# A change to a kernel

A Trainium2 kernel in raw Bass for eight cores. Each change is traced through the code before it is run; then its result is given, and at the end why.

## The inputs

From the reference program:

~~~python
D_MODEL = 1024
BATCH = 8
SEQ = 2048
DEPTH = 4
CHUNK = 64
D_MIX = D_MODEL
D_MLSTM = D_MIX // 2
D_POOL = D_MIX - D_MLSTM
N_MLSTM_HEADS = 4
HEAD_DIM = D_MLSTM // N_MLSTM_HEADS
POOL_WINDOWS = (2, 4, 8, 16)
N_POOL_GROUPS = len(POOL_WINDOWS)
POOL_GROUP_DIM = D_POOL // N_POOL_GROUPS
CONV_WIDTH = 4
D_FF = 4 * D_MODEL
OFF_Q = 0
OFF_K = OFF_Q + D_MLSTM
OFF_V = OFF_K + D_MLSTM
OFF_G = OFF_V + D_MLSTM
OFF_O = OFF_G + 2 * N_MLSTM_HEADS
OFF_P = OFF_O + D_MLSTM
D_IN = OFF_P + D_POOL
ALPHA = (2.0 * DEPTH) ** 0.25
BETA = (8.0 * DEPTH) ** -0.25
LN_EPS = 1e-5
def setup_inputs(seed: int = 0) -> dict:
    key = jax.random.key(seed)
    ks = jax.random.split(key, 16)
    L = DEPTH
    nrm = jax.random.normal
    x = nrm(ks[0], (BATCH, SEQ, D_MODEL), jnp.float32)
    w_in = nrm(ks[1], (L, D_MODEL, D_IN), jnp.float32) * D_MODEL ** -0.5
    b_i = 0.1 * nrm(ks[2], (L, N_MLSTM_HEADS), jnp.float32)
    b_f = jnp.linspace(3.0, 6.0, N_MLSTM_HEADS, dtype=jnp.float32)[None] + 0.1 * nrm(ks[3], (L, N_MLSTM_HEADS), jnp.float32)
    b_gate = jnp.concatenate([b_i, b_f], axis=-1)
    w_conv = nrm(ks[4], (L, CONV_WIDTH, 2 * D_MLSTM), jnp.float32) * CONV_WIDTH ** -0.5
    hn_g = 1.0 + 0.02 * nrm(ks[5], (L, D_MLSTM), jnp.float32)
    w_pool = nrm(ks[6], (L, N_POOL_GROUPS, POOL_GROUP_DIM, POOL_GROUP_DIM), jnp.float32) * POOL_GROUP_DIM ** -0.5
    pool_scale = 1.0 + 0.02 * nrm(ks[7], (L, D_POOL), jnp.float32)
    w_out = nrm(ks[8], (L, D_MIX, D_MODEL), jnp.float32) * (D_MIX ** -0.5) * BETA
    ln1_g = 1.0 + 0.02 * nrm(ks[9], (L, D_MODEL), jnp.float32)
    ln1_b = 0.02 * nrm(ks[10], (L, D_MODEL), jnp.float32)
    w_ff1 = nrm(ks[11], (L, D_MODEL, D_FF), jnp.float32) * D_MODEL ** -0.5
    w_ff2 = nrm(ks[12], (L, D_FF, D_MODEL), jnp.float32) * (D_FF ** -0.5) * BETA
    ln2_g = 1.0 + 0.02 * nrm(ks[13], (L, D_MODEL), jnp.float32)
    ln2_b = 0.02 * nrm(ks[14], (L, D_MODEL), jnp.float32)
    return {"x": x, "w_in": w_in, "b_gate": b_gate, "w_conv": w_conv, "hn_g": hn_g,
            "w_pool": w_pool, "pool_scale": pool_scale, "w_out": w_out,
            "ln1_g": ln1_g, "ln1_b": ln1_b, "w_ff1": w_ff1, "w_ff2": w_ff2,
            "ln2_g": ln2_g, "ln2_b": ln2_b}
~~~

## The kernel

This version passes the check below. Parts that the changes do not touch are left out, as marked.

~~~python
import math
from collections import namedtuple
from contextlib import ExitStack
import numpy as np
import concourse.bass as bass
import concourse.mybir as mybir
from concourse.bass_utils import run_bass_kernel_spmd
F32 = mybir.dt.float32
BF16 = mybir.dt.bfloat16
AF = mybir.ActivationFunctionType
ALU = mybir.AluOpType
AX = mybir.AxisListType
S = 2048
D = 1024
DIN = 2568
DFF = 4096
NSEG = 4
SEG = 512
ALPHA = (2.0 * 4) ** 0.25
LN_EPS = 1e-5
LNK = math.log(128.0 ** -0.5)
FRING = 3
MRING = 2
FBANKS = (0, 1, 2, 3, 4, 5, 6, 7)
MBANKS = (0, 1, 2, 3, 4, 5, 6, 7)
LEAD = 2.5
CALM = 1.0
LATE = 4.0
DMA_US = 7.5
DMA_LAT = 3.0
DVE_FROM = 1
ROWS_US = 7.0
GT_AT = (1, 2, 4)
X_AT = (6.0, 46.0, 56.0, 66.0)
X_STEP = 2.6
M_AT = (15.0, 20.0, 32.0, 38.0, 26.0)
Step = namedtuple("Step", "kind l s i b banks sq")
Want = namedtuple("Want", "kind l s i b")
def blocks(L):
    out = [(0, (0,)), (0, (1,)), (0, (2, 3))]
    for l in range(1, L):
        out += [(l, (0, 1)), (l, (2, 3))]
    return out
def mixer_stream(l, s):
    w = []
    def add(*kinds):
        for kind, i in kinds:
            w.append(Want(kind, l, s, i, -1))
    first = (l, s) == (0, 0)
    add(("gate", 0), ("o", 0), ("o", 1), ("o", 2), ("o", 3), ("proj", 0), ("proj", 1), ("gt0", 0))
    for t in range(8):
        if 0 < t < 7:
            add(("proj", t + 1))
        if l < DVE_FROM:
            add(("conv", t))
        else:
            add(("dconv", t), ("silu", t))
        if t in GT_AT:
            add(("gt%d" % (GT_AT.index(t) + 1), 0))
        if first and t % 2 == 0:
            add(("pool", t // 2))
        if first and t % 2 == 1:
            add(("pmap", t // 2))
    add(("ktr", 0), ("v", 0), ("s", 0))
    if not first:
        add(("pool", 0))
    for c in range(4):
        if c < 3:
            add(("ktr", c + 1), ("v", c + 1))
        add(("oo", c), ("dc", c))
        if c:
            add(("ht", c - 1))
        if c < 3:
            add(("s", c + 1))
            if not first:
                add(("pool", c + 1))
        add(("hn", c))
        if not first:
            add(("pmap", c))
    add(("outp", 0), ("outp", 1), ("outp", 2), ("ht", 3))
    add(*(("outp", c) for c in range(3, 8)))
    return w
def norm_stream(which, l, s, last):
    w = []
    for c in range(4):
        if which == 0:
            w += [Want("cast0", l, s, c, -1), Want("tr0", l, s, c, -1)]
            continue
        if c == 0:
            w.append(Want("lns%d" % which, l, s, 0, -1))
        if c < 3:
            w.append(Want("lns%d" % which, l, s, c + 1, -1))
        w.append(Want("lna%d" % which, l, s, c, -2 if last else -1))
        if not last:
            w.append(Want("tr%d" % which, l, s, c, -1))
    return w
# ... lines 97 to 111 left out
N_BANKS = {"dconv": 0, "silu": 0, "gt2": 2, "oo": 2, "dc": 2, "gt0": 0, "hn": 0, "cast0": 0, "lns1": 0, "lna1": 0, "lns2": 0, "lna2": 0}
U = 0.2157
PE_US = {"gate": 8 * U, "o": 8 * U, "pool": 8 * U, "proj": 8 * U, "v": 8 * U, "outp": 8 * U, "f1": 8 * U, "f2": 8 * U, "conv": 4 * U,
         "pmap": U, "gt1": 0.13, "gt2": 0.34, "gt3": 0.22, "ktr": 0.22, "s": 0.22, "oo": 0.45, "dc": 0.24, "ht": 0.22, "tr0": 0.45, "tr1": 0.45, "tr2": 0.45}
SEM = 0.12
def parts(x):
# ... lines 118 to 120 left out
    if k == "o":
        return [("ACT", 1.9 if i == 0 else 0.6, ["PE"], 1)]
# ... lines 123 to 134 left out
    if k == "proj" and l >= DVE_FROM:
# ... lines 136 to 141 left out
    if k == "proj":
        return [("POOL", 2.9, [("conv", l, s, i - 2, "PE")] if i >= 2 else [], 0),
# ... lines 144 to 170 left out
    if k == "cast0":
        n = s * 4 + i - 2
        return [("DVE", 1.1, [("tr0", 0, n // 4, n % 4, "PE")] if n >= 0 else [], 0)]
# ... lines 174 to 178 left out
def needs(x):
    k, l, s, i = x.kind, x.l, x.s, x.i
    if k == "gate":
        return [("tr2", l - 1, s, 3, "ACT") if l else ("tr0", 0, s, 3, "ACT")]
    if k == "gt1":
        return [("gt0", l, s, 0, "DVE")]
    if k == "gt2":
        return [("gt1", l, s, 0, "ACT")]
    if k == "gt3":
        return [("gt2", l, s, 0, "ACT")]
    if k == "pmap":
        return [("pool", l, s, i, "DVE")]
    if k == "conv":
        return [("proj", l, s, i, "ACT"), ("proj", l, s, i, "DG")]
    if k in ("ktr", "s"):
        return [("conv" if l < DVE_FROM else "silu", l, s, 7, "ACT")]
    if k == "oo":
        return [("s", l, s, i, "DVE"), ("v", l, s, i, "DVE"), ("dc", l, s, i - 1, "ACT") if i else ("gt2", l, s, 0, "ACT")]
    if k == "dc":
        return [("ktr", l, s, i, "ACT"), ("v", l, s, i, "DVE")]
    if k == "ht":
        return [("hn", l, s, i, "ACT")]
    if k == "outp":
        return [("ht", l, s, i % 4, "DVE"), ("pmap", l, s, 3, "ACT")]
    if k == "tr0":
        return [("cast0", l, s, i, "DVE")]
    if k in ("tr1", "tr2"):
        return [("lna" + k[2], l, s, i, "ACT")]
    if k == "f1":
        return [("tr1", l, s, 3, "ACT")]
    if k == "f2":
        return [("f1", l, s, (i[0], j), "SQ") for j in range(8)]
    return []
M_LAST = (("o", 3), ("proj", 3), ("proj", 7), ("pool", 3), ("v", 3), ("outp", 3), ("outp", 7))
M_FIRST = {("o", 0): 0, ("proj", 0): 1, ("proj", 4): 2, ("v", 0): 3, ("pool", 0): 4, ("outp", 0): 5, ("outp", 4): 6}
def x_at(x):
    return X_AT[x.s] + (X_STEP * x.i if x.s == 0 else 0.0)
def m_slot(i):
    if i < 5:
        return (("m", 0), ("m", 1), ("f", 0), ("f", 2), ("f", 1))[i]
    return "m", (i + 1) % MRING
def m_use(i):
    return 0 if i < 5 else (i - 5) // MRING + 1
def m_next(x):
    return "f" if (x.l, x.s) == (0, 0) and (x.kind, x.i) in (("proj", 7), ("v", 3), ("pool", 3)) else "m"
def f_last(x, segs):
    if x.s != segs[-1]:
        return False
    return (x.kind == "f1" and x.i[1] in (3, 7)) or (x.kind == "f2" and x.i[2] == 3)
def schedule(L):
    blks = blocks(L)
    norm1, norm2, mixer, mlp = [], [], [], []
    for s in range(NSEG):
        norm1 += norm_stream(0, 0, s, False)
    order = [(l, s) for l in range(L) for s in range(NSEG)]
# ... lines 234 to 236 left out
    per_seg = len(mixer) // len(order)
# ... lines 238 to 245 left out
    after = {}
# ... lines 247 to 252 left out
    free = dict.fromkeys(("PE", "ACT", "DVE", "POOL", "SP", "DMA"), 0.0)
    bank_free = [0.0] * 8
# ... lines 255 to 258 left out
    idle = 0.0
    def need_time(deps):
        t = 0.0
        for d in deps:
            if d not in end:
                return None
            t = max(t, end[d] + SEM)
        return t
    def banks_of(n, x):
        pool = FBANKS if n == "mlp" else MBANKS
        return sorted(pool, key=lambda bk: (bank_free[bk], bk))[:N_BANKS.get(x.kind, 1)]
    def start_of(n, x):
        if x.kind in PE_US:
# ... lines 272 to 288 left out
        deps = []
# ... lines 290 to 296 left out
        if t is not None and x.kind in ("lna1", "lna2") and rows not in (None, (x.kind, x.l)):
# ... lines 298 to 306 left out
        at = {n: start_of(n, x) for n, x in heads}
# ... lines 308 to 324 left out
        banks = []
# ... lines 326 to 329 left out
        if x.kind in PE_US:
# ... lines 331 to 347 left out
        for eng, us, deps, frees in parts(x):
# ... lines 349 to 377 left out
    def __init__(self, eng):
        self.eng = eng
        self.seen = {}
    def wait_ge(self, sem, value):
        if value > 0 and self.seen.get(id(sem), 0) < value:
            self.eng.wait_ge(sem, value)
            self.seen[id(sem)] = value
def build(depth=4):
    L = depth
    nc = bass.Bass("TRN2", target_bir_lowering=False)
    x_d = nc.dram_tensor("x", [S, D], F32, kind="ExternalInput").ap()
    w_in_d = nc.dram_tensor("w_in", [L, D, DIN], F32, kind="ExternalInput").ap()
    b_gate_d = nc.dram_tensor("b_gate", [L, 8], F32, kind="ExternalInput").ap()
    w_conv_d = nc.dram_tensor("w_conv", [L, 4, D], F32, kind="ExternalInput").ap()
    hn_g_d = nc.dram_tensor("hn_g", [L, 512], F32, kind="ExternalInput").ap()
    w_pool_d = nc.dram_tensor("w_pool", [L, 4, 128, 128], F32, kind="ExternalInput").ap()
    pool_scale_d = nc.dram_tensor("pool_scale", [L, 512], F32, kind="ExternalInput").ap()
    w_out_d = nc.dram_tensor("w_out", [L, D, D], F32, kind="ExternalInput").ap()
    ln_d = [nc.dram_tensor(n, [L, D], F32, kind="ExternalInput").ap() for n in ("ln1_g", "ln1_b", "ln2_g", "ln2_b")]
    w_ff1_d = nc.dram_tensor("w_ff1", [L, D, DFF], F32, kind="ExternalInput").ap()
    w_ff2_d = nc.dram_tensor("w_ff2", [L, DFF, D], F32, kind="ExternalInput").ap()
    y_d = nc.dram_tensor("y", [S, D], F32, kind="ExternalOutput").ap()
    gscr_d = nc.dram_tensor("gscr", [L, NSEG, 8, SEG], F32, kind="Internal").ap()
# ... lines 401 to 408 left out
        if st.kind in ("lna1", "lna2"):
# ... lines 410 to 419 left out
    with ExitStack() as es:
        def sb(name, shape, dt):
            return es.enter_context(nc.sbuf_tensor(name, shape, dt))
        def sem(name):
            return es.enter_context(nc.semaphore(name))
        XF = sb("XF", [128, 16, D], F32)
        XB = sb("XB", [128, 8, S], BF16)
        H = sb("H", [128, 8, 1024], BF16)
        FR = [sb(f"FR{i}", [128, 8, 512], BF16) for i in range(FRING)]
        MR = [sb(f"MR{i}", [128, 8, 512], BF16) for i in range(MRING)]
        QT = sb("QT", [128, 4, 512], BF16)
        KT = sb("KT", [128, 4, 512], BF16)
        YM = sb("YM", [128, 4, 512], BF16)
        YP = sb("YP", [128, 4, 512], BF16)
        LNG = sb("LNG", [128, D], F32)
        LNB = sb("LNB", [128, D], F32)
        XH = [sb(f"XH{i}", [128, D], BF16) for i in range(2)]
        UQ = [sb(f"UQ{i}", [128, 516], BF16) for i in range(2)]
        CA0 = sb("CA0", [128, 512], F32)
        DG = [CA0[:, 256 * i:256 * i + 256].bitcast(BF16).rearrange("p (a c) -> p a c", c=128) for i in range(2)]
        PB = [sb(f"PB{i}", [128, 528], BF16) for i in range(2)]
        WS = sb("WS", [128, 512], F32)
        G8 = WS[0:8, :]
        CA = [CA0[:, :], WS[:, :]]
        DF = [sb(f"DF{i}", [128, 512], BF16) for i in range(2)]
        KTOK = [sb(f"KTOK{i}", [128, 4, 128], BF16) for i in range(2)]
        VP = [sb(f"VP{i}", [128, 4, 129], BF16) for i in range(2)]
        AT = [sb(f"AT{i}", [128, 4, 128], BF16) for i in range(2)]
        HN = sb("HN", [128, 4, 128], BF16)
        C = sb("C", [128, 4, 129], F32)
        CB = sb("CB", [128, 4, 129], BF16)
        GI = sb("GI", [16, 128], F32)
        GF = sb("GF", [16, 128], F32)
        NA = sb("NA", [16, 128], F32)
        GM = sb("GM", [16, 4], F32)
        ROW = sb("ROW", [1, 32], F32)
        MFULL = sb("MFULL", [1, 4, 5], F32)
        MC = sb("MC", [1, 16], F32)
        TR = sb("TR", [1, 16], F32)
        SCR = sb("SCR", [1, 16], F32)
        NMC = sb("NMC", [16, 2], F32)
        SCB = sb("SCB", [128, 16], F32)
        ET = sb("ET", [128, 16], F32)
        THRT = sb("THRT", [128, 16], F32)
        BST = sb("BST", [128, 4, 6], F32)
        MV = [sb(f"MV{i}", [128, 4, 2], F32) for i in range(2)]
        DN = sb("DN", [128, 4], F32)
        DN2 = sb("DN2", [128, 4], F32)
        VE = [sb(f"VE{i}", [128, 4], F32) for i in range(2)]
        SS = [sb(f"SS{i}", [128, 4], F32) for i in range(2)]
        MN = [sb(f"MN{i}", [128, 4], F32) for i in range(2)]
        NB = [sb(f"NB{i}", [128, 4], F32) for i in range(2)]
        LST = {w: sb(f"LST{w}", [128, 2, 6], F32) for w in (1, 2)}
        LMV = {w: [sb(f"LMV{w}{i}", [128, 2], F32) for i in range(2)] for w in (1, 2)}
        LVE = {w: [sb(f"LVE{w}{i}", [128, 1], F32) for i in range(2)] for w in (1, 2)}
        LRS = {w: [sb(f"LRS{w}{i}", [128, 1], F32) for i in range(2)] for w in (1, 2)}
        HALO = sb("HALO", [128, 8, 4], BF16)
        PHALO = sb("PHALO", [128, 4, 16], BF16)
        WSC = sb("WSC", [128, 4], F32)
        CS = sb("CS", [128, 16], F32)
        IDENTB = sb("IDENTB", [128, 128], BF16)
        IDENTF = sb("IDENTF", [128, 128], F32)
        MASK = sb("MASK", [128, 128], BF16)
        ONESR = sb("ONESR", [16, 128], F32)
        NHALF = sb("NHALF", [128, 4], F32)
        INVC = sb("INVC", [128, 16], F32)
        PRM2T = sb("PRM2T", [128, 8 * L], F32)
        WCVT = sb("WCVT", [128, 32 * L], F32)
        BG = sb("BG", [8, 4], F32)
        WP = [sb(f"WP{i}", [128, 4, 128], BF16) for i in range(1)]
        GW = sb("GW", [128, 8, 8], BF16)
        PS = [es.enter_context(nc.psum_tensor(f"PS{i}", [128, 512], F32)) for i in range(8)]
        PRMS = H[:, 0, 0:512].bitcast(F32).rearrange("p (a c) -> p a c", c=128)
        ONESF = LNG[:, 0:128]
        full = [sem(f"bank_full{i}") for i in range(8)]
        f_landed = [sem(f"mlp_w_landed{i}") for i in range(FRING)]
# ... lines 496 to 506 left out
        consts_made = sem("consts_made")
        params_made = sem("params_made")
# ... lines 509 to 513 left out
        pool_dg = sem("pool_dg")
        act_ca = sem("act_ca")
        dve_cv = sem("dve_cv")
# ... lines 517 to 546 left out
        MI = {"o": 0, "q": 1, "k": 2, "v": 3, "p": 4, "wo0": 5, "wo1": 6}
        MCOL = {"q": 0, "k": 512, "v": 1024, "o": 1544, "p": 2056}
        def gate_v(l, s, k):
            return 19 * (l * 4 + s) + l + 1 + k
        def xb_in(q, l, s):
            if l == 0:
                q.wait_ge(act_xb[0], s * 4 + 4)
            else:
                q.wait_ge(act_xb[2], ((l - 1) * 4 + s) * 4 + 4)
        def done(q, kind, l, s, i):
            b, u = bank_at[(kind, l, s, i)][-1]
            q.wait_ge(full[b], u + 1)
        def uq_read(q, l, s, i):
            g = l * 4 + s
            if i < 2 and g == 0:
                return
            pl, ps_ = (l, s) if i >= 2 else prior(l, s)
            if pl < DVE_FROM:
                done(q, "conv", pl, ps_, (i - 2) % 8)
            else:
                q.wait_ge(dve_cv, 3 * ((pl * 4 + ps_) * 8 + (i - 2) % 8 - 32 * DVE_FROM) + 3)
        def prior(l, s):
            return divmod(l * 4 + s - 1, 4)
        def f_tiles():
            for l, segs in blks:
                for qq in range(4):
                    for i in range(2):
                        c0 = qq * 1024 + i * 512
                        yield w_ff1_d[l][:, c0:c0 + 512].rearrange("(k p) n -> p k n", p=128)
                    for i in range(2):
                        yield w_ff2_d[l][qq * 1024:(qq + 1) * 1024, i * 512:(i + 1) * 512].rearrange("(k p) n -> p k n", p=128)
        def m_tiles():
            for l in range(L):
                for s in range(NSEG):
                    for n in ("o", "q", "k", "v", "p"):
                        yield w_in_d[l][:, MCOL[n]:MCOL[n] + 512].rearrange("(k p) n -> p k n", p=128)
                    for i in range(2):
                        yield w_out_d[l][:, i * 512:(i + 1) * 512].rearrange("(k p) n -> p k n", p=128)
        def pool_program():
# ... lines 586 to 589 left out
            def fill_f(i):
                if i < len(ft):
                    e.dma_start(out=FR[i % FRING][:, :, :], in_=ft[i]).then_inc(f_landed[i % FRING], 16)
            def fill_m(i):
                if i < len(mt):
                    ring, j = m_slot(i)
                    if ring == "m":
                        e.dma_start(out=MR[j][:, :, :], in_=mt[i]).then_inc(m_landed[j], 16)
                    else:
                        e.dma_start(out=FR[j][:, :, :], in_=mt[i]).then_inc(f_landed[j], 16)
            def fill_gw(l):
                with nc.allow_non_contiguous_dma(reason="gate weights, 32B rows"):
                    e.dma_start(out=GW[:, :, :], in_=w_in_d[l][:, 1536:1544].rearrange("(k p) n -> p k n", p=128)).then_inc(gw_landed, 16)
            def fill_wp(l):
                e.dma_start(out=WP[0][:, :, :], in_=w_pool_d[l].rearrange("g c d -> c g d")).then_inc(wp_landed, 16)
            fill_m(0)
            fill_gw(0)
            fill_m(1)
            fill_wp(0)
            for nm in (4, 2, 3):
                fill_m(nm)
            nm = 5
            e.memset(ONESR[:], 1.0).then_inc(consts_made, 1)
            e.memset(NHALF[:], -0.5).then_inc(consts_made, 1)
            e.memset(ONESF, 1.0).then_inc(consts_made, 1)
            for t in range(16):
                e.memset(INVC[:, t:t + 1], 1.0 / (t + 1)).then_inc(consts_made, 1)
            q.wait_ge(consts_made, 3)
            for dst, op in ((IDENTF, ALU.is_equal), (IDENTB, ALU.is_equal), (MASK, ALU.is_ge)):
                e.affine_select(out=dst[:], in_=ONESF, pattern=[[1, 128]], compare_op=op, fill=0.0, base=0,
                                channel_multiplier=-1).then_inc(consts_made, 1)
            q.wait_ge(consts_made, 22)
            for kind, l, s, i, b, banks, sq in steps:
                g = l * 4 + s
                if kind == "gate":
# ... lines 625 to 631 left out
                elif kind == "proj":
                    t = i
                    n = g * 8 + t
                    uq_read(q, l, s, t)
                    q.wait_ge(params_made, 2)
                    if s == 0:
                        e.memset(UQ[t % 2][:, 0:3], 0.0).then_inc(pool_uqh, 1)
                    else:
                        q.wait_ge(pool_halo, n - 8 + 1)
                        e.tensor_copy(out=UQ[t % 2][:, 0:3], in_=HALO[:, t, 0:3]).then_inc(pool_uqh, 1)
                    if l < DVE_FROM:
                        for j in range(4):
                            c = l * 32 + j * 8 + t
                            ins = e.tensor_scalar(out=DG[t % 2][:, j, :], in0=IDENTB[:, :], scalar1=WCVT[:, c:c + 1], scalar2=None, op0=ALU.mult)
                        ins.then_inc(pool_dg, 1)
                    q.wait_ge(act_uq, n + 1)
                    q.wait_ge(pool_uqh, n + 1)
                    e.tensor_copy(out=HALO[:, t, 0:3], in_=UQ[t % 2][:, 512:515]).then_inc(pool_halo, 1)
                elif kind == "pool":
                    n = g * 4 + i
# ... lines 652 to 692 left out
        def sp_program():
            q, e = Queue(nc.sync), nc.sync
            def load_x(s):
                for c in range(4):
                    t = s * 4 + c
                    e.dma_start(out=XF[:, t, :], in_=x_d[t * 128:(t + 1) * 128, :]).then_inc(x_landed[s] if s else x0_landed[c], 16)
            def load_g(r):
                kind, l = runs[r]
                a = 0 if kind == "lna1" else 2
                e.dma_start(out=LNG[:, :], in_=ln_d[a][l:l + 1, :].to_broadcast([128, D])).then_inc(rows_landed, 16)
            def load_b(r):
                kind, l = runs[r]
                a = 1 if kind == "lna1" else 3
                e.dma_start(out=LNB[:, :], in_=ln_d[a][l:l + 1, :].to_broadcast([128, D])).then_inc(rows_landed, 16)
            load_x(0)
            for kind, l, s, i, b, banks, sq in steps:
                g = l * 4 + s
                if kind == "gate":
# ... lines 711 to 713 left out
                    if g:
                        q.wait_ge(dve_gate, gate_v(*prior(l, s), 19))
                    e.dma_start(out=GI[0:16, :], in_=gscr_d[l, s, 0:4, :].rearrange("g (c t) -> (g c) t", t=128)).then_inc(gi_landed, 16)
                    e.dma_start(out=GF[0:16, :], in_=gscr_d[l, s, 4:8, :].rearrange("g (c t) -> (g c) t", t=128)).then_inc(gf_landed, 16)
                    if g == 0:
                        for xs in range(1, NSEG):
                            load_x(xs)
                        q.wait_ge(consts_made, 22)
                        load_g(0)
                        load_b(0)
# ... lines 724 to 737 left out
        def pe_program():
            q, e = Queue(nc.tensor), nc.tensor
            emptied = {}
            def bank(bu, by, value):
                b, u = bu
                if b in emptied:
                    q.wait_ge(*emptied[b])
                emptied[b] = (by, value)
                return PS[b]
            def use_m(g, name):
                i = g * 7 + MI[name]
                ring, j = m_slot(i)
                q.wait_ge((m_landed if ring == "m" else f_landed)[j], 16 * (m_use(i) + 1))
                return (MR if ring == "m" else FR)[j]
            f_base = {}
            def use_f(b, qq, i):
                n = b * 16 + qq * 4 + i
                if n == len(blks) * 16 - 1:
                    m = L * NSEG * 7
                    q.wait_ge(m_landed[m_slot(m)[1]], 16 * (m_use(m) + 1))
                    return MR[m_slot(m)[1]]
                q.wait_ge(f_landed[n % FRING], 16 * (n // FRING + 2))
                return FR[n % FRING]
            q.wait_ge(consts_made, 22)
            for kind, l, s, i, b, banks, sq in steps:
                g = l * 4 + s
                tok = slice(s * SEG, (s + 1) * SEG)
                if kind == "gate" and g == 0:
# ... lines 766 to 768 left out
                    e.transpose(out=PS[2][:, 0:8 * L], in_=PRMS[0:8 * L, 0, :], identity=IDENTF[0:8 * L, 0:8 * L])
                    e.transpose(out=PS[2][:, 128:128 + 32 * L], in_=PRMS[0:32 * L, 1, :], identity=IDENTF[0:32 * L, 0:32 * L]).then_inc(params_made, 1)
                    emptied[2] = (params_made, 3)
                if kind == "gate":
# ... lines 773 to 778 left out
                elif kind in ("o", "pool", "proj"):
                    if kind == "o":
# ... lines 781 to 785 left out
                    else:
                        W, h = use_m(g, "q" if i < 4 else "k"), i % 4
                        if l < DVE_FROM:
                            ps = bank(banks[0], act_uq, g * 8 + i + 1)
                        else:
                            ps = bank(banks[0], act_ca, g * 8 + i + 1 - 32 * DVE_FROM)
# ... lines 792 to 816 left out
                elif kind == "conv":
# ... lines 818 to 820 left out
                    q.wait_ge(pool_dg, g * 8 + i + 1)
                    for j in range(4):
                        ins = e.matmul(ps[:, :], lhsT=DG[i % 2][:, j, :], rhs=UQ[i % 2][:, j:j + 512], start=j == 0, stop=j == 3)
# ... lines 824 to 830 left out
                elif kind == "v":
                    W = use_m(g, "v")
# ... lines 833 to 870 left out
                elif kind == "outp":
                    hf, c = divmod(i, 4)
                    W = use_m(g, "wo%d" % hf)
# ... lines 874 to 890 left out
                elif kind == "f1":
                    qq, j = i
                    W = use_f(b, qq, j // 4)
# ... lines 894 to 898 left out
                elif kind == "f2":
                    qq, hf, c = i
                    W = use_f(b, qq, 2 + hf)
# ... lines 902 to 908 left out
        def act_program():
            q, e = Queue(nc.scalar), nc.scalar
            def bank(bu):
                b, u = bu
                q.wait_ge(full[b], u + 1)
                return PS[b]
# ... lines 915 to 919 left out
            for kind, l, s, i, b, banks, sq in steps:
                g = l * 4 + s
                if kind in ("lna1", "lna2"):
                    w = int(kind[3])
                    n = g * 4 + i
                    if not (w == 2 and l == L - 1):
# ... lines 926 to 928 left out
                        else:
# ... lines 930 to 972 left out
                elif kind == "pmap":
                    c = 4 * L + l * 4 + i
                    ps = bank(banks[0])
                    q.wait_ge(params_made, 2)
                    if g:
                        done(q, "outp", *prior(l, s), 7)
                    e.activation(out=YP[:, i, :], in_=ps[:, :], func=AF.Identity, scale=PRM2T[:, c:c + 1]).then_inc(act_yp, 1)
                elif kind == "proj":
# ... lines 981 to 983 left out
                    if n >= 2:
                        q.wait_ge(pool_halo, n - 1)
                    e.activation(out=UQ[i % 2][:, 3:515], in_=ps[:, :], func=AF.Identity).then_inc(act_uq, 1)
                    if l >= DVE_FROM:
                        c = l * 32 + 24 + i
                        if l == DVE_FROM and s == 0:
                            done(q, "conv", l - 1, 3, 7)
                        q.wait_ge(act_silu, n - 1)
                        q.wait_ge(dve_df, g * 4)
                        q.wait_ge(g8_stored, 16 * (g + 1))
                        e.activation(out=CA[i % 2], in_=ps[:, :], func=AF.Identity, scale=WCVT[:, c:c + 1]).then_inc(act_ca, 1)
                elif kind == "silu":
                    n = g * 8 + i
                    done(q, "oo", *prior(l, s), 3)
                    q.wait_ge(dve_cv, 3 * (n - 32 * DVE_FROM) + 3)
# ... lines 999 to 1032 left out
                elif kind == "f1":
# ... lines 1034 to 1040 left out
                    else:
                        q.wait_ge(params_made, 1)
                    h = H[:, j, p:p + 512]
                    e.activation(out=h, in_=ps[:, :], func=AF.Relu).then_inc(act_hr, 1)
# ... lines 1045 to 1047 left out
        def dve_program():
            q, e = Queue(nc.vector), nc.vector
            def bank(bu):
                b, u = bu
                q.wait_ge(full[b], u + 1)
                return PS[b]
            q.wait_ge(consts_made, 22)
            for kind, l, s, i, b, banks, sq in steps:
                g = l * 4 + s
                if kind == "cast0":
# ... lines 1058 to 1064 left out
                    e.tensor_copy(out=XH[n % 2][:, :], in_=XF[:, n, :]).then_inc(dve_xh0, 1)
                elif kind == "gate" and s == 0:
                    if g == 0:
                        q.wait_ge(params_made, 1)
                        e.tensor_copy(out=PRM2T[:, 0:8 * L], in_=PS[2][:, 0:8 * L])
                        e.tensor_copy(out=WCVT[:, 0:32 * L], in_=PS[2][:, 128:128 + 32 * L]).then_inc(params_made, 2)
                    q.wait_ge(dve_gate, gate_v(l - 1, 3, 19) if l else 0)
                    e.memset(MFULL[0:1, :, :], 0.0).then_inc(dve_gate, 1)
                    q.wait_ge(dve_gate, gate_v(l, 0, 0))
                elif kind == "gt0":
                    q.wait_ge(act_gate, 6 * g + 3)
                    e.tensor_tensor_scan(out=NA[:, :], data0=ONESR[:, :], data1=GF[:, :], initial=0.0, op0=ALU.mult, op1=ALU.add).then_inc(dve_gate, 1)
                    q.wait_ge(gi_landed, 16 * (g + 1))
                    q.wait_ge(dve_gate, gate_v(l, s, 1))
                    e.tensor_tensor(out=GI[:, :], in0=GI[:, :], in1=NA[:, :], op=ALU.add).then_inc(dve_gate, 1)
                    q.wait_ge(dve_gate, gate_v(l, s, 2))
                    e.tensor_reduce(out=GM[:, 2:3], in_=GI[:, :], axis=AX.X, op=ALU.max).then_inc(dve_gate, 1)
                    e.tensor_scalar(out=GM[:, 0:1], in0=NA[:, 127:128], scalar1=-1.0, scalar2=None, op0=ALU.mult).then_inc(dve_gate, 1)
                    q.wait_ge(dve_gate, gate_v(l, s, 4))
                    e.tensor_tensor(out=GM[:, 1:2], in0=GM[:, 2:3], in1=GM[:, 0:1], op=ALU.add).then_inc(dve_gate, 1)
# ... lines 1085 to 1114 left out
                elif kind == "gt3":
# ... lines 1116 to 1120 left out
                    q.wait_ge(dve_gate, gate_v(l, s, 18))
                    e.tensor_tensor(out=THRT[:, :], in0=THRT[:, :], in1=THRT[:, :], op=ALU.mult).then_inc(dve_gate, 1)
                elif kind == "pool":
                    n = g * 4 + i
# ... lines 1125 to 1129 left out
                    if l >= DVE_FROM:
# ... lines 1131 to 1141 left out
                    if c0:
                        m = l * 4 + i
                        q.wait_ge(dve_first, 2 * m)
                        e.tensor_tensor(out=CS[:, 0:c0], in0=WS[:, 0:c0], in1=INVC[:, 0:c0], op=ALU.mult).then_inc(dve_first, 1)
                        q.wait_ge(dve_first, 2 * m + 1)
                        e.tensor_tensor(out=DF[i % 2][:, 0:c0], in0=CS[:, 0:c0], in1=pb[:, 16:16 + c0], op=ALU.subtract).then_inc(dve_first, 1)
                    e.scalar_tensor_tensor(out=DF[i % 2][:, c0:512], in0=WS[:, c0:512], scalar=1.0 / win, in1=pb[:, 16 + c0:528],
                                           op0=ALU.mult, op1=ALU.subtract).then_inc(dve_df, 1)
                elif kind == "dconv":
                    n = g * 8 + i
                    m = n - 32 * DVE_FROM
                    q.wait_ge(act_uq, n + 1)
                    q.wait_ge(pool_uqh, n + 1)
                    q.wait_ge(act_ca, m + 1)
                    for j in range(3):
                        c = l * 32 + j * 8 + i
                        q.wait_ge(dve_cv, 3 * m + j)
                        e.scalar_tensor_tensor(out=CA[i % 2], in0=UQ[i % 2][:, j:j + 512], scalar=WCVT[:, c:c + 1], in1=CA[i % 2],
                                               op0=ALU.mult, op1=ALU.add).then_inc(dve_cv, 1)
                elif kind == "v":
                    n = g * 4 + i
# ... lines 1163 to 1288 left out
_NAMES = ["x", "w_in", "b_gate", "w_conv", "hn_g", "w_pool", "pool_scale", "w_out",
          "ln1_g", "ln1_b", "w_ff1", "w_ff2", "ln2_g", "ln2_b"]
def kernel(**inputs):
    arrs = {k: np.ascontiguousarray(np.asarray(inputs[k], dtype=np.float32)) for k in _NAMES}
    B = arrs["x"].shape[0]
    L = arrs["w_in"].shape[0]
    nc = build(depth=L)
    in_maps = []
    for b in range(B):
        m = {k: arrs[k] for k in _NAMES if k != "x"}
        m["x"] = np.ascontiguousarray(arrs["x"][b])
        in_maps.append(m)
    res = run_bass_kernel_spmd(nc, in_maps, core_ids=list(range(B)))
    return np.stack([res.results[b]["y"] for b in range(B)], axis=0).astype(np.float32)
~~~

## The check

Each version is built for the chip and then run in the instruction-level simulator with its race detector on. The run must end, and the outputs must be finite and agree with the reference within bounds. A version can fail by a data race, a semaphore race, a deadlock, NaN or inf, wrong values, a read of memory that it has not written, or a refusal by the build. The simulator fills memory that was never written with NaN and refuses most reads of bytes that still belong to an earlier tile.

## Change 1, to the kernel above

~~~diff
--- before.py
+++ after.py
@@ -28,12 +28,13 @@
 LATE = 4.0
 DMA_US = 7.5
 DMA_LAT = 3.0
-DVE_FROM = 1
+DVE_FROM = 2
 ROWS_US = 7.0
 GT_AT = (1, 2, 4)
-X_AT = (6.0, 46.0, 56.0, 66.0)
+GT_FIRST = (3, 4, 6)
+X_AT = (6.0, 60.0, 105.0, 113.0)
 X_STEP = 2.6
-M_AT = (15.0, 20.0, 32.0, 38.0, 26.0)
+M_AT = (20.0, 26.5, 40.0, 46.5, 33.5)
 Step = namedtuple("Step", "kind l s i b banks sq")
 Want = namedtuple("Want", "kind l s i b")
 def blocks(L):
@@ -47,23 +48,25 @@
         for kind, i in kinds:
             w.append(Want(kind, l, s, i, -1))
     first = (l, s) == (0, 0)
-    add(("gate", 0), ("o", 0), ("o", 1), ("o", 2), ("o", 3), ("proj", 0), ("proj", 1), ("gt0", 0))
+    os = [("o", c) for c in range(4)]
+    add(*(os + [("gate", 0)] if first else [("gate", 0)] + os))
+    add(("proj", 0), ("proj", 1), ("gt0", 0))
     for t in range(8):
         if 0 < t < 7:
             add(("proj", t + 1))
-        if l < DVE_FROM:
+        if l * 4 + s < DVE_FROM:
             add(("conv", t))
         else:
             add(("dconv", t), ("silu", t))
-        if t in GT_AT:
-            add(("gt%d" % (GT_AT.index(t) + 1), 0))
-        if first and t % 2 == 0:
+        at = GT_FIRST if first else GT_AT
+        if t in at:
+            add(("gt%d" % (at.index(t) + 1), 0))
+        if first and t % 2 == 1:
             add(("pool", t // 2))
-        if first and t % 2 == 1:
-            add(("pmap", t // 2))
+            if t > 1:
+                add(("pmap", t // 2 - 1))
     add(("ktr", 0), ("v", 0), ("s", 0))
-    if not first:
-        add(("pool", 0))
+    add(("pmap", 3) if first else ("pool", 0))
     for c in range(4):
         if c < 3:
             add(("ktr", c + 1), ("v", c + 1))
@@ -119,7 +122,7 @@
     if k == "gate":
         return [("ACT", 0.67, ["PE"], 1), ("SP", 8.5, ["ACT"], 0)]
     if k == "o":
-        return [("ACT", 1.9 if i == 0 else 0.6, ["PE"], 1)]
+        return [("ACT", 1.9 if i == 0 else 0.6, ["PE"], 1)] + ([("POOL", 9.8, [], 0)] if (l, s, i) == (0, 0, 0) else [])
     if k == "gt0":
         return [("ACT", 1.9, [("gate", l, s, 0, "SP")], 0), ("DVE", 1.5, ["ACT"], 0)]
     if k == "gt1":
@@ -132,7 +135,7 @@
         return [("ACT", 0.6, ["PE"], 1), ("POOL", 0.6, ["ACT"], 0), ("DVE", 2.2, ["ACT"], 0)]
     if k == "pmap":
         return [("ACT", 0.7, ["PE"], 1)]
-    if k == "proj" and l >= DVE_FROM:
+    if k == "proj" and l * 4 + s >= DVE_FROM:
         last = [("dconv", l, s, i - 2, "DVE")] if i >= 2 else []
         return [("POOL", 0.4, last, 0), ("ACT", 1.35, ["PE"] + last, 1), ("POOL", 0.4, ["ACT"], 0)]
     if k == "dconv":
@@ -140,7 +143,7 @@
     if k == "silu":
         return [("ACT", 1.9 if i == 0 else 0.6, [("dconv", l, s, i, "DVE")], 0)]
     if k == "proj":
-        return [("POOL", 2.9, [("conv", l, s, i - 2, "PE")] if i >= 2 else [], 0),
+        return [("POOL", 2.9 if l * 4 + s > 1 or ((l, s) == (0, 0) and i < 4) else 0.4, [("conv", l, s, i - 2, "PE")] if i >= 2 else [], 0),
                 ("ACT", 0.6, ["PE"] + ([("conv", l, s, i - 2, "PE")] if i >= 2 else []), 1), ("POOL", 0.25, ["ACT"], 0)]
     if k == "conv":
         return [("ACT", 1.9 if i == 0 else 0.6, ["PE"], 1)]
@@ -170,7 +173,8 @@
         return [("DVE", 2.65, [(("lns" + k[3]), l, s, i, "POOL")], 0), ("ACT", 1.1, ["DVE", tr] if i else ["DVE"], 0)]
     if k == "cast0":
         n = s * 4 + i - 2
-        return [("DVE", 1.1, [("tr0", 0, n // 4, n % 4, "PE")] if n >= 0 else [], 0)]
+        deps = [("tr0", 0, n // 4, n % 4, "PE")] if n >= 0 else []
+        return [("DVE", 1.1, deps + [("tr1", 0, 0, 3, "PE")] if s > 1 else deps, 0)]
     if k in ("tr0", "tr1", "tr2"):
         return [("ACT", 1.05, ["PE"], 1)]
     if k == "f1":
@@ -178,7 +182,7 @@
     return [("DVE", 0.7, ["PE"], 1)]
 def needs(x):
     k, l, s, i = x.kind, x.l, x.s, x.i
-    if k == "gate":
+    if k in ("gate", "o"):
         return [("tr2", l - 1, s, 3, "ACT") if l else ("tr0", 0, s, 3, "ACT")]
     if k == "gt1":
         return [("gt0", l, s, 0, "DVE")]
@@ -189,9 +193,10 @@
     if k == "pmap":
         return [("pool", l, s, i, "DVE")]
     if k == "conv":
-        return [("proj", l, s, i, "ACT"), ("proj", l, s, i, "DG")]
+        dg = {0: ("o", 0, 0, 0, "POOL") if i < 4 else ("proj", 0, 0, i - 4, "POOL"), 1: ("proj", 0, 0, 3, "POOL")}
+        return [("proj", l, s, i, "ACT"), dg.get(l * 4 + s, ("proj", l, s, i, "DG"))]
     if k in ("ktr", "s"):
-        return [("conv" if l < DVE_FROM else "silu", l, s, 7, "ACT")]
+        return [("conv" if l * 4 + s < DVE_FROM else "silu", l, s, 7, "ACT")]
     if k == "oo":
         return [("s", l, s, i, "DVE"), ("v", l, s, i, "DVE"), ("dc", l, s, i - 1, "ACT") if i else ("gt2", l, s, 0, "ACT")]
     if k == "dc":
@@ -215,7 +220,7 @@
     return X_AT[x.s] + (X_STEP * x.i if x.s == 0 else 0.0)
 def m_slot(i):
     if i < 5:
-        return (("m", 0), ("m", 1), ("f", 0), ("f", 2), ("f", 1))[i]
+        return (("m", 0), ("m", 1), ("f", 0), ("f", 1), ("f", 2))[i]
     return "m", (i + 1) % MRING
 def m_use(i):
     return 0 if i < 5 else (i - 5) // MRING + 1
@@ -228,12 +233,15 @@
 def schedule(L):
     blks = blocks(L)
     norm1, norm2, mixer, mlp = [], [], [], []
-    for s in range(NSEG):
+    order = [(l, s) for l in range(L) for s in range(NSEG)]
+    for s in (0, 1):
         norm1 += norm_stream(0, 0, s, False)
-    order = [(l, s) for l in range(L) for s in range(NSEG)]
     for l, s in order:
         mixer += mixer_stream(l, s)
         norm1 += norm_stream(1, l, s, False)
+        if (l, s) == (0, 0):
+            for later in (2, 3):
+                norm1 += norm_stream(0, 0, later, False)
     per_seg = len(mixer) // len(order)
     share = []
     for b, (l, segs) in enumerate(blks):
@@ -251,6 +259,7 @@
     streams = {"norm2": norm2, "norm1": norm1, "mixer": mixer, "mlp": mlp}
     pos = dict.fromkeys(streams, 0)
     free = dict.fromkeys(("PE", "ACT", "DVE", "POOL", "SP", "DMA"), 0.0)
+    free["DMA"] = M_AT[3]
     bank_free = [0.0] * 8
     uses = [0] * 8
     end, steps = {}, []
@@ -546,6 +555,10 @@
         dve_ffn = sem("dve_ffn")
         MI = {"o": 0, "q": 1, "k": 2, "v": 3, "p": 4, "wo0": 5, "wo1": 6}
         MCOL = {"q": 0, "k": 512, "v": 1024, "o": 1544, "p": 2056}
+        def dg_of(g, t):
+            return H[:, t, SEG:2 * SEG].rearrange("p (a c) -> p a c", c=128) if g < 2 else DG[t % 2]
+        def dg_made(g, t):
+            return (t + 1, 8)[g] if g < 2 else (g - 1) * 8 + t + 1
         def gate_v(l, s, k):
             return 19 * (l * 4 + s) + l + 1 + k
         def xb_in(q, l, s):
@@ -561,10 +574,10 @@
             if i < 2 and g == 0:
                 return
             pl, ps_ = (l, s) if i >= 2 else prior(l, s)
-            if pl < DVE_FROM:
+            if pl * 4 + ps_ < DVE_FROM:
                 done(q, "conv", pl, ps_, (i - 2) % 8)
             else:
-                q.wait_ge(dve_cv, 3 * ((pl * 4 + ps_) * 8 + (i - 2) % 8 - 32 * DVE_FROM) + 3)
+                q.wait_ge(dve_cv, 3 * ((pl * 4 + ps_) * 8 + (i - 2) % 8 - 8 * DVE_FROM) + 3)
         def prior(l, s):
             return divmod(l * 4 + s - 1, 4)
         def f_tiles():
@@ -602,13 +615,13 @@
                     e.dma_start(out=GW[:, :, :], in_=w_in_d[l][:, 1536:1544].rearrange("(k p) n -> p k n", p=128)).then_inc(gw_landed, 16)
             def fill_wp(l):
                 e.dma_start(out=WP[0][:, :, :], in_=w_pool_d[l].rearrange("g c d -> c g d")).then_inc(wp_landed, 16)
+            def make_dg(g, t):
+                for j in range(4):
+                    c = (g // 4) * 32 + j * 8 + t
+                    ins = e.tensor_scalar(out=dg_of(g, t)[:, j, :], in0=IDENTB[:, :], scalar1=WCVT[:, c:c + 1], scalar2=None, op0=ALU.mult)
+                ins.then_inc(pool_dg, 1)
             fill_m(0)
             fill_gw(0)
-            fill_m(1)
-            fill_wp(0)
-            for nm in (4, 2, 3):
-                fill_m(nm)
-            nm = 5
             e.memset(ONESR[:], 1.0).then_inc(consts_made, 1)
             e.memset(NHALF[:], -0.5).then_inc(consts_made, 1)
             e.memset(ONESF, 1.0).then_inc(consts_made, 1)
@@ -619,9 +632,18 @@
                 e.affine_select(out=dst[:], in_=ONESF, pattern=[[1, 128]], compare_op=op, fill=0.0, base=0,
                                 channel_multiplier=-1).then_inc(consts_made, 1)
             q.wait_ge(consts_made, 22)
+            fill_m(1)
+            fill_wp(0)
+            for nm in (4, 2, 3):
+                fill_m(nm)
+            nm = 5
             for kind, l, s, i, b, banks, sq in steps:
                 g = l * 4 + s
-                if kind == "gate":
+                if (kind, g, i) == ("o", 0, 0):
+                    q.wait_ge(params_made, 3)
+                    for t in range(4):
+                        make_dg(0, t)
+                elif kind == "gate":
                     if s == NSEG - 1 and l + 1 < L:
                         done(q, "gate", l, s, 0)
                         fill_gw(l + 1)
@@ -639,11 +661,10 @@
                     else:
                         q.wait_ge(pool_halo, n - 8 + 1)
                         e.tensor_copy(out=UQ[t % 2][:, 0:3], in_=HALO[:, t, 0:3]).then_inc(pool_uqh, 1)
-                    if l < DVE_FROM:
-                        for j in range(4):
-                            c = l * 32 + j * 8 + t
-                            ins = e.tensor_scalar(out=DG[t % 2][:, j, :], in0=IDENTB[:, :], scalar1=WCVT[:, c:c + 1], scalar2=None, op0=ALU.mult)
-                        ins.then_inc(pool_dg, 1)
+                    if g == 0 and t < 4:
+                        make_dg(0, t + 4)
+                    elif 1 < g < DVE_FROM:
+                        make_dg(g, t)
                     q.wait_ge(act_uq, n + 1)
                     q.wait_ge(pool_uqh, n + 1)
                     e.tensor_copy(out=HALO[:, t, 0:3], in_=UQ[t % 2][:, 512:515]).then_inc(pool_halo, 1)
@@ -715,12 +736,16 @@
                         q.wait_ge(dve_gate, gate_v(*prior(l, s), 19))
                     e.dma_start(out=GI[0:16, :], in_=gscr_d[l, s, 0:4, :].rearrange("g (c t) -> (g c) t", t=128)).then_inc(gi_landed, 16)
                     e.dma_start(out=GF[0:16, :], in_=gscr_d[l, s, 4:8, :].rearrange("g (c t) -> (g c) t", t=128)).then_inc(gf_landed, 16)
-                    if g == 0:
-                        for xs in range(1, NSEG):
-                            load_x(xs)
-                        q.wait_ge(consts_made, 22)
-                        load_g(0)
-                        load_b(0)
+                elif (kind, g, i) == ("v", 0, 0):
+                    q.wait_ge(f_landed[m_slot(3)[1]], 16)
+                    load_x(1)
+                    q.wait_ge(consts_made, 22)
+                    load_g(0)
+                    load_b(0)
+                elif (kind, g, i) == ("outp", 0, 0):
+                    done(q, "v", 0, 0, 3)
+                    load_x(2)
+                    load_x(3)
                 elif kind in ("lna1", "lna2"):
                     w = int(kind[3])
                     n = g * 4 + i
@@ -762,7 +787,7 @@
             for kind, l, s, i, b, banks, sq in steps:
                 g = l * 4 + s
                 tok = slice(s * SEG, (s + 1) * SEG)
-                if kind == "gate" and g == 0:
+                if kind == "o" and g == 0 and i == 0:
                     q.wait_ge(prm_landed, 16 * 4)
                     if 2 in emptied:
                         q.wait_ge(*emptied[2])
@@ -777,6 +802,7 @@
                         ins = e.matmul(ps[0:8, 0:512], lhsT=GW[:, k, :], rhs=XB[:, k, tok], start=k == 0, stop=k == 7)
                     ins.then_inc(full[banks[0][0]], 1)
                 elif kind in ("o", "pool", "proj"):
+                    xb_in(q, l, s)
                     if kind == "o":
                         W, h = use_m(g, "o"), i
                         ps = bank(banks[0], act_o, g * 4 + i + 1)
@@ -785,10 +811,10 @@
                         ps = bank(banks[0], act_pb, g * 4 + i + 1)
                     else:
                         W, h = use_m(g, "q" if i < 4 else "k"), i % 4
-                        if l < DVE_FROM:
+                        if l * 4 + s < DVE_FROM:
                             ps = bank(banks[0], act_uq, g * 8 + i + 1)
                         else:
-                            ps = bank(banks[0], act_ca, g * 8 + i + 1 - 32 * DVE_FROM)
+                            ps = bank(banks[0], act_ca, g * 8 + i + 1 - 8 * DVE_FROM)
                     for k in range(8):
                         ins = e.matmul(ps[:, :], lhsT=W[:, k, h * 128:(h + 1) * 128], rhs=XB[:, k, tok], start=k == 0, stop=k == 7)
                     ins.then_inc(full[banks[0][0]], 1)
@@ -818,9 +844,9 @@
                     ps = bank(banks[0], act_silu, g * 8 + i + 1)
                     q.wait_ge(pool_uqh, g * 8 + i + 1)
                     q.wait_ge(act_uq, g * 8 + i + 1)
-                    q.wait_ge(pool_dg, g * 8 + i + 1)
+                    q.wait_ge(pool_dg, dg_made(g, i))
                     for j in range(4):
-                        ins = e.matmul(ps[:, :], lhsT=DG[i % 2][:, j, :], rhs=UQ[i % 2][:, j:j + 512], start=j == 0, stop=j == 3)
+                        ins = e.matmul(ps[:, :], lhsT=dg_of(g, i)[:, j, :], rhs=UQ[i % 2][:, j:j + 512], start=j == 0, stop=j == 3)
                     ins.then_inc(full[banks[0][0]], 1)
                 elif kind == "ktr":
                     ps = bank(banks[0], act_ktok, g * 4 + i + 1)[:, 0:256].bitcast(BF16)
@@ -926,7 +952,9 @@
                         if n:
                             pl, ps_ = divmod((n - 1) // 4, 4)
                             done(q, "tr%d" % w, pl, ps_, (n - 1) % 4)
-                        else:
+                        if n == 0:
+                            done(q, "tr0", 0, 1 if w == 1 else 3, 3)
+                        elif n == 4 and w == 1:
                             done(q, "tr0", 0, 3, 3)
                         q.wait_ge(dve_ap[w], 2 * n + 2)
                         e.activation(out=XH[w - 1][:, :], in_=XF[:, s * 4 + i, :], func=AF.Identity).then_inc(act_xh[w], 1)
@@ -984,10 +1012,10 @@
                     if n >= 2:
                         q.wait_ge(pool_halo, n - 1)
                     e.activation(out=UQ[i % 2][:, 3:515], in_=ps[:, :], func=AF.Identity).then_inc(act_uq, 1)
-                    if l >= DVE_FROM:
+                    if l * 4 + s >= DVE_FROM:
                         c = l * 32 + 24 + i
-                        if l == DVE_FROM and s == 0:
-                            done(q, "conv", l - 1, 3, 7)
+                        if g == DVE_FROM:
+                            done(q, "conv", *prior(l, s), 7)
                         q.wait_ge(act_silu, n - 1)
                         q.wait_ge(dve_df, g * 4)
                         q.wait_ge(g8_stored, 16 * (g + 1))
@@ -995,7 +1023,7 @@
                 elif kind == "silu":
                     n = g * 8 + i
                     done(q, "oo", *prior(l, s), 3)
-                    q.wait_ge(dve_cv, 3 * (n - 32 * DVE_FROM) + 3)
+                    q.wait_ge(dve_cv, 3 * (n - 8 * DVE_FROM) + 3)
                     dst = QT if i < 4 else KT
                     e.activation(out=dst[:, i % 4, :], in_=CA[i % 2], func=AF.Silu).then_inc(act_silu, 1)
                 elif kind == "conv":
@@ -1040,6 +1068,8 @@
                         done(q, "f2", blks[b - 1][0], blks[b - 1][1][-1], (3, 1, 3))
                     else:
                         q.wait_ge(params_made, 1)
+                    if p:
+                        done(q, "conv", 0, 1, 7)
                     h = H[:, j, p:p + 512]
                     e.activation(out=h, in_=ps[:, :], func=AF.Relu).then_inc(act_hr, 1)
                     if sq == "ACT":
@@ -1051,7 +1081,6 @@
                 b, u = bu
                 q.wait_ge(full[b], u + 1)
                 return PS[b]
-            q.wait_ge(consts_made, 22)
             for kind, l, s, i, b, banks, sq in steps:
                 g = l * 4 + s
                 if kind == "cast0":
@@ -1062,12 +1091,15 @@
                         q.wait_ge(x0_landed[i], 16)
                     if n >= 2:
                         done(q, "tr0", 0, (n - 2) // 4, (n - 2) % 4)
+                    if s > 1:
+                        done(q, "tr1", 0, 0, 3)
                     e.tensor_copy(out=XH[n % 2][:, :], in_=XF[:, n, :]).then_inc(dve_xh0, 1)
-                elif kind == "gate" and s == 0:
-                    if g == 0:
+                elif (kind, g, i) == ("o", 0, 0):
+                        q.wait_ge(consts_made, 22)
                         q.wait_ge(params_made, 1)
                         e.tensor_copy(out=PRM2T[:, 0:8 * L], in_=PS[2][:, 0:8 * L])
                         e.tensor_copy(out=WCVT[:, 0:32 * L], in_=PS[2][:, 128:128 + 32 * L]).then_inc(params_made, 2)
+                elif kind == "gate" and s == 0:
                     q.wait_ge(dve_gate, gate_v(l - 1, 3, 19) if l else 0)
                     e.memset(MFULL[0:1, :, :], 0.0).then_inc(dve_gate, 1)
                     q.wait_ge(dve_gate, gate_v(l, 0, 0))
@@ -1127,7 +1159,7 @@
                     q.wait_ge(act_pb, n + 1)
                     q.wait_ge(pool_pbh, n + 1)
                     q.wait_ge(g8_stored, 16 * (g + 1))
-                    if l >= DVE_FROM:
+                    if l * 4 + s >= DVE_FROM:
                         q.wait_ge(act_silu, g * 8 + 8)
                     q.wait_ge(dve_df, n)
                     q.wait_ge(dve_ws, 2 * n)
@@ -1149,7 +1181,7 @@
                                            op0=ALU.mult, op1=ALU.subtract).then_inc(dve_df, 1)
                 elif kind == "dconv":
                     n = g * 8 + i
-                    m = n - 32 * DVE_FROM
+                    m = n - 8 * DVE_FROM
                     q.wait_ge(act_uq, n + 1)
                     q.wait_ge(pool_uqh, n + 1)
                     q.wait_ge(act_ca, m + 1)
~~~

### Trace

1. Hunks in order.
- Constants: `DVE_FROM` becomes 2 and counts segments g = 4l+s; new `GT_FIRST`; `X_AT` and `M_AT` are retimed.
- `mixer_stream`: the first segment does o before gate, pools at odd t, and pmaps later.
- `parts`, `needs`: cost and dependency entries; `cast0` for s > 1 depends on `tr1(0,0,3)`.
- `m_slot`: tile 3 (v) moves from FR[2] to FR[1], and tile 4 (p) from FR[1] to FR[2].
- `schedule`: tr0 of segments 2 and 3 follows norm 1 of segment (0,0).
- `dg_of`, `dg_made`, `make_dg`: diagonals for g < 2 live in the upper half of H; `pool_dg` is counted accordingly.
- Pool: DMA issue is moved after the constants; diagonals are made at o and proj.
- SP: x and LN row loads move to v and outp steps.
- PE: parameter transposes move to o; `xb_in` is added.
- ACT: XH waits, `done("conv", 0, 1, 7)` before H writes with p nonzero.
- DVE: the early `consts_made` wait moves; parameter copies move to o.

2. Segment offsets. With `DVE_FROM` = 2, the first dconv has n = 16 and m = 16 - 8*2 = 0, so `act_ca` >= 1 and `dve_cv` values 0, 1, 2 follow. At n = 17, m = 1. The last, n = 127, has m = 111 and final count 336. `uq_read` for g = 2, i = 0 takes the prior segment (0,1), 1 < 2, hence conv 6. For i = 2 it asks 3*(16-16)+3 = 3. The PE bank release in proj uses the same offset. These agree.

3. Do the diagonals survive in H? H[:, t, 512:1024] is 512 bf16, viewed as 4 by 128. PRMS is H[:, 0, 0:512], so there is no overlap. `make_dg(0, 0..3)` gives `pool_dg` 1 to 4 at o 0, and proj 0..3 gives 5 to 8. Conv g = 0, t = 0 asks 1, t = 7 asks 8; g = 1 asks 8 and reuses them, since both segments are layer 0. For g >= 2 no conv is issued, and `1 < g < DVE_FROM` is never true. The writer of H's upper half is ACT's Relu, closed by `done(q, "conv", 0, 1, 7)` under `if p`.

4. Parameters. PE transposes at o 0 raise `params_made` to 1. DVE waits 1, copies, adds 2; Pool waits 3 before reading WCVT. IDENTB is Pool's own, behind `consts_made` 22. On DVE the stream has only cast0 before o 0 among work that can start, and cast0 reads XF, not constants. `emptied[2] = (params_made, 3)` still protects PS[2].

5. XH. lna1 n = 0 waits `tr0(0,1,3)`; cast0 n = 8 waits `tr1(0,0,3)` and `tr0(0,1,2)`; lna1 n = 4 waits `tr0(0,3,3)`. The norm1 stream order is exactly this, so those cannot cross. lna2 n = 0 waits `tr0(0,3,3)`. It needs most of the first MLP block, groups of 8*0.2157 = 1.73 us, about 100 us after `tr1(0,0,3)`; eight small tr0 steps fit in that. The deciding scheduler lines are left out, but a deadlock is not indicated.

6. x loads. SP reaches v (0,0,0) after gate, waits `f_landed[1]` >= 16 for tile 3, then loads segment 1. cast0 of segment 1 waits for that load; nothing printed in SP's path to it waits for DVE at g = 0.

7. The slot swap. Before, k, p, v sat in FR[0], FR[1], FR[2]. Now k is FR[0], v is FR[1], p is FR[2]. Who refills these first? `m_next` returns "f" for (proj,7), (v,3) and (pool,3) of the first segment: the last readers of k, v and p. Refill is `fill_f(i)`, into FR[i % 3], so the first three MLP tiles go to FR[0], FR[1], FR[2], and `use_f` asks 16*(n//3+2) of each, i.e. 32 for n = 0, 1, 2.

8. In what order do the last readers come? In the first stream at t = 6 proj 7 is added; at t = 7 pool 3; only after the loop v 0, with v 1 to 3 later. So the order is proj 7, pool 3, v 3. The old order was the same: proj 7 and pool 3 at t = 6, then v 3. The old slots freed as FR[0], FR[1], FR[2], matching tiles 0, 1, 2. The new slots free as FR[0], FR[2], FR[1].

9. Is the refill sequential? The Pool lines that issue it are left out. `m_next` gives only a ring name, not a slot, and `nm = 5` is a running counter for the other ring; the printed shape is a running tile number. On that reading, Pool at pool 3 waits for the p reads and issues `fill_f(1)`. That writes FR[1], where v still lies unread.

10. Does anything hold this DMA behind the v matmuls? `use_m(g, "v")` waits `f_landed[1]` >= 16, which is a lower bound already met by tile 3; it does not block a later write. `done(pool,0,0,3)` is a PE event before v 0 in PE order. The Trainium skill's DMA page says that two DMAs through one engine are not ordered and only a completion semaphore orders them, so the overwrite is unordered even with tile 3's own landing, whose first waiters shown, PE at v and SP at v, come later.

11. Consequences on that reading: PE's v 0 to v 3 read FR[1] while or after the FF1 tile lands there. Also `f_landed[1]` may have two DMAs in flight, so a mixed count could meet 16; that is a second-order symptom. At v 3, `fill_f(2)` into FR[2] is harmless, p being read long before.

12. Could the hidden lines pick the slot from `m_slot`? Then `fill_f(2)` would precede `fill_f(1)` and all would be well. No printed line suggests it.

13. Weighing: the diagonals, offsets, XH and parameter paths close. The slot swap without a matching swap in refill order leaves an unordered DMA write to FR[1] against PE reads of the v weights, on every schedule, since stream order is fixed. The expected report is a data race, with wrong values or a semaphore race as lesser alternatives; the remaining doubt lies in the unseen refill lines.

Verdict before the run: it fails with a data race (chance of passing: 27 in 100).

### Result

The version failed with a data race.

~~~text
RaceCondition: Single-core race (core 0)
WRITE(FR1) without proper synchronization with prior op READ(FR1) which is PE instruction #216, but this WRITE is only synchronized with PE instructions through #210. The current op is SDMA packets on SWDGE queue 0 (qPoolDynamic) engines 0,1,2,3,4,5,6,7,8,9,10,11,12,13,14,15 (#10 on engine 0).
Prior Instruction I-2912 :  PE Matmult out=[dt.float32@PS5_set:[[512, 128], [1, 512]]] in=[dt.bfloat16@FR1_set:[[4096, 128], [1, 512]], dt.bfloat16@XB_set:[[16384, 128], [1, 128]]] start_tensor_calc=True stop_tensor_calc=False tile_size=(128, 128) tile_position=(0, 0) 
Current Instruction I-170 :  PL DMACopy out=[dt.bfloat16@FR1_set:[[4096, 128], [512, 8], [1, 512]]] in=[dt.float32@w_ff1_set+512:[[4096, 128], [524288, 8], [1, 512]]] queue=qPoolDynamic mode=Copy oob_is_err=True cce_op=AluOpType.bypass single_packet=False ant_dge_precooked=False  update:S[mlp_w_landed1]+=16
~~~

## Trying a fix

Step 9 found it: the unordered write is tile 1 (`w_ff1_set+512`) into FR1, and PE #216 is a v matmul past the awaited #210. `m_slot` must again free FR slots in tile order, with p in FR[1] and v in FR[2]; `use_m` and SP's wait follow it.

~~~diff
--- before.py
+++ after.py
@@ -221,5 +221,5 @@
 def m_slot(i):
     if i < 5:
-        return (("m", 0), ("m", 1), ("f", 0), ("f", 1), ("f", 2))[i]
+        return (("m", 0), ("m", 1), ("f", 0), ("f", 2), ("f", 1))[i]
     return "m", (i + 1) % MRING
 def m_use(i):
~~~

The last readers come as proj 7, pool 3, v 3, and now free FR[0], FR[1], FR[2], the order in which `fill_f` takes them. Each slot still gets one early count of 16, so `use_m` and `use_f` keep their totals. A second fault could show later, in the diagonals kept in H, the moved x loads or the XH waits under left-out schedule lines, but those paths closed in the trace, so a pass is likely. Chance of passing: 85 in 100.

The patched version passed the check.

The run confirms that the restored slots close the race and that no second fault shows in the check; the patched version was not run on a chip. The patch cures the fault and adds no wait. It gives up only the change's exchange of v's and p's slots. That `fill_f` takes the slots in order after `proj` 7, `pool` 3 and `v` 3 rests in part on left-out Pool lines.

## Why change 1 failed

The rule comes from the code: a slot may be refilled only when the refill is ordered after the last read of the slot that the running index selects, here by a wait of the Pool queue, direct or through other waits. Before the change, the slot tuple `("f", 2), ("f", 1)` made the order of last readers and the order of refills agree, so the wait made for each refill also covered its slot.

A chip is exposed too. By the Trainium skill's DMA page a DMA engine does not wait on semaphores, so here only a wait on the issuing sequencer can order this transfer after PE's v reads. Here none covers the v reads, so the v projection may use FF1 weights (not run).

The trace in hindsight. The verdict before the run was right. Steps 7 to 10 decided it. Step 1 is false in "DMA issue is moved after the constants": `fill_m(0)` and `fill_gw(0)` stay before them; only `fill_m(1)`, `fill_wp(0)` and tiles 4, 2, 3 move. Step 9 rested on left-out refill lines; the reported write of the second FF1 tile bears it out and closes step 12's doubt. Step 11's second symptom, two DMAs counted on `f_landed[1]`, is likely absent from the patched version: the early tile in FR[1] is p there, and the `pool` matmuls that precede the refill need it landed, though the PE line that waits for it is left out.

To carry over. When weight tiles are given other slots of a ring whose refills follow a running index, list each slot's last reader in issue order and check that a wait orders the refill with that slot's index after it.
